# A change to a kernel

A Trainium2 kernel in Tile. Each change is traced through the code before it is run; then its result is given, and at the end why.

## The inputs

From the reference program:

~~~python
D_MODEL = 2048
BATCH = 1
SEQ = 256
DEPTH = 1
FOX_HEADS = 8
FOX_HD = 128
FOX_WIDTH = FOX_HEADS * FOX_HD
Q_BLOCK = 128
MLSTM_HEADS = 4
MLSTM_DQK = 128
MLSTM_DV = 256
MLSTM_QK_WIDTH = MLSTM_HEADS * MLSTM_DQK
MLSTM_V_WIDTH = MLSTM_HEADS * MLSTM_DV
MLSTM_CHUNK = 64
D_FF = 5632
CONV_W = 3
EPS = 1e-6
OFF_FQ = 0
OFF_FK = OFF_FQ + FOX_WIDTH
OFF_FV = OFF_FK + FOX_WIDTH
OFF_FF = OFF_FV + FOX_WIDTH
OFF_MQ = OFF_FF + FOX_HEADS
OFF_MK = OFF_MQ + MLSTM_QK_WIDTH
OFF_MV = OFF_MK + MLSTM_QK_WIDTH
OFF_MO = OFF_MV + MLSTM_V_WIDTH
OFF_MI = OFF_MO + MLSTM_V_WIDTH
OFF_MF = OFF_MI + MLSTM_HEADS
OFF_GA = OFF_MF + MLSTM_HEADS
OFF_GM = OFF_GA + D_MODEL
D_IN = OFF_GM + D_MODEL
kernel_name = "hybrid_fox_mlstm_convffn"
_drawn_inputs = setup_inputs
def setup_inputs(seed: int = 0) -> dict:
    key = jax.random.key(seed)
    ks = jax.random.split(key, 20)
    nrm = lambda k, shape, s: jax.random.normal(k, shape, jnp.float32) * s
    L = DEPTH
    return {
        "x": nrm(ks[0], (BATCH, SEQ, D_MODEL), 1.0),
        "norm1_g": 1.0 + nrm(ks[1], (L, D_MODEL), 0.1),
        "w_in": nrm(ks[2], (L, D_MODEL, D_IN), D_MODEL ** -0.5),
        "fox_f_bias": jnp.linspace(1.0, 4.0, FOX_HEADS, dtype=jnp.float32)[None] + nrm(ks[3], (L, FOX_HEADS), 0.1),
        "q_norm_g": 1.0 + nrm(ks[4], (L, FOX_HD), 0.1),
        "k_norm_g": 1.0 + nrm(ks[5], (L, FOX_HD), 0.1),
        "m_i_bias": nrm(ks[6], (L, MLSTM_HEADS), 0.1),
        "m_f_bias": jnp.linspace(3.0, 6.0, MLSTM_HEADS, dtype=jnp.float32)[None] + nrm(ks[7], (L, MLSTM_HEADS), 0.1),
        "m_norm_g": 1.0 + nrm(ks[8], (L, MLSTM_HEADS, MLSTM_DV), 0.1),
        "w_proj_a": nrm(ks[9], (L, FOX_WIDTH, D_MODEL), FOX_WIDTH ** -0.5),
        "w_proj_m": nrm(ks[10], (L, MLSTM_V_WIDTH, D_MODEL), MLSTM_V_WIDTH ** -0.5),
        "w_out": nrm(ks[11], (L, D_MODEL, D_MODEL), D_MODEL ** -0.5),
        "norm2_g": 1.0 + nrm(ks[12], (L, D_MODEL), 0.1),
        "w_up": nrm(ks[13], (L, D_MODEL, 2 * D_FF), D_MODEL ** -0.5),
        "conv_w": nrm(ks[14], (L, CONV_W, 2 * D_FF), CONV_W ** -0.5),
        "conv_b": nrm(ks[15], (L, 2 * D_FF), 0.02),
        "w_down": nrm(ks[16], (L, D_FF, D_MODEL), D_FF ** -0.5),
    }
def setup_inputs(seed=0):
    import zlib
    import numpy as np
    out = dict(_drawn_inputs(seed))
    spreads = {}
    factors = {'q_norm_g': 3.284, 'k_norm_g': 2.945, 'm_i_bias': 200.0, 'conv_b': 4.05}
    for name, (base, spread) in spreads.items():
        noise = np.random.default_rng([zlib.crc32(name.encode()), seed]).standard_normal(out[name].shape)
        drawn = base * np.exp(spread * noise) if base else spread * noise
        out[name] = __import__('jax').numpy.asarray(drawn.astype(out[name].dtype))
    for name, factor in factors.items():
        out[name] = (out[name] * factor).astype(out[name].dtype)
    return out
~~~

## The kernel

This version passes the check below. Parts that the changes do not touch are left out, as marked.

~~~python
from contextlib import ExitStack
import numpy as np
import concourse.bass as bass
import concourse.tile as tile
from concourse import mybir
from concourse._compat import with_exitstack
from concourse.masks import make_causal_mask, make_identity, make_upper_triangular
F32 = mybir.dt.float32
F32R = mybir.dt.float32r
BF16 = mybir.dt.bfloat16
AF = mybir.ActivationFunctionType
ALU = mybir.AluOpType
AX = mybir.AxisListType
P = 128
D = 2048
S = 256
KD = D // P
FH, FD = 8, 128
MH, MDK, MDV = 4, 128, 256
FOXW = FH * FD
MW = MH * MDV
DFF = 5632
NF = DFF // P
EPS = 1e-6
# ... lines 25 to 30 stand in the diff
CST = C_CONV + 2 * NF * 4
@with_exitstack
def trunk(ctx: ExitStack, tc: tile.TileContext, a):
    nc = tc.nc
    const = ctx.enter_context(tc.tile_pool(name="const", bufs=1))
    wpool = ctx.enter_context(tc.tile_pool(name="wpool", bufs=3))
    big = ctx.enter_context(tc.tile_pool(name="big", bufs=1))
    work = ctx.enter_context(tc.tile_pool(name="work", bufs=2))
    dram = ctx.enter_context(tc.tile_pool(name="dram", bufs=1, space=bass.MemoryType.DRAM))
    psacc = ctx.enter_context(tc.tile_pool(name="psacc", bufs=4, space=bass.MemoryType.PSUM))
    psaux = ctx.enter_context(tc.tile_pool(name="psaux", bufs=4, space=bass.MemoryType.PSUM))
    def acc_tile(name):
# ... lines 43 to 75 stand in the diff
        nc.sync.dma_start(raws[i][:, c], src[:, c])
    def split_sub(j):
        if j >= len(subs_of) or j in subs:
            return
# ... lines 80 to 92 stand in the diff
                src.rearrange("p (i c) -> p i c", i=2), ALU.subtract,
            )
        elif kind == "b21":
            src = raw[:, 1536:]
            nc.vector.tensor_tensor(sums[:, 1024:1536], raw[:, 1024:1536], sums[:, :512], ALU.subtract)
        elif kind == "t13":
            src = sums[:, :1024]
            nc.vector.tensor_tensor(sums[:, 1536:], raw[:, 1536:], sums[:, 1024:1536], ALU.subtract)
        else:
            src = sums[:, 1024:]
        wh = wpool.tile([P, 1024], F32R, tag="wh", bufs=3, name=f"wh{j}")
        wl = wpool.tile([P, 1024], F32R, tag="wl", bufs=3, name=f"wl{j}")
        nc.scalar.activation(wh[:, :n], src, AF.Copy)
        nc.vector.tensor_tensor(wl[:, :n], src, wh[:, :n].bitcast(F32), ALU.subtract)
        subs[j] = (wh[:, :n], wl[:, :n])
    state = {"sub": 0}
    def next_sub(ahead=2):
        j = state["sub"]
        state["sub"] = j + 1
        i = subs_of[j][0]
        for c in range(i, i + 3):
            load_chunk(c)
        for q in range(j, j + ahead):
            split_sub(q)
        return subs.pop(j)
    tasks = []
    def run_tasks(n):
        for _ in range(min(n, len(tasks))):
            tasks.pop(0)()
    def put(hi, lo, src, scale=None):
        if scale is None:
            nc.scalar.activation(hi, src, AF.Copy)
            nc.vector.tensor_tensor(lo, src, hi.bitcast(F32), ALU.subtract)
        else:
            nc.scalar.activation(hi, src, AF.Copy, scale=scale)
# ... lines 128 to 136 stand in the diff
        for tok in range(2):
            t = slice(tok * P, (tok + 1) * P)
            for o, w in zip(outs[tok], wh):
                mm(o, act[k][:, 1, t], w, first, False)
            for o, w in zip(outs[tok], wh):
                mm(o, act[k][:, 0, t], w, False, False)
            for o, w in zip(outs[tok], wl):
                mm(o, act[k][:, 0, t], w, False, last)
    def block_b(name, act, n_k, n, k0=0, per_chunk=1, pool=acc_tile):
        outs = [[pool(f"{name}_{tok}")[:, :n]] for tok in range(2)]
        for k in range(0, n_k, 2):
            wh, wl = next_sub()
            for q in range(2):
                ws = slice(q * n, (q + 1) * n)
                product_b(
                    outs, act, k0 + k + q, [wh[:, ws]], [wl[:, ws]],
                    k + q == 0, k + q == n_k - 1,
                )
            if k % 4 == 2:
                run_tasks(per_chunk)
        return [o[0] for o in outs]
    def products_a(z, act, ks, wh, wl, first, last):
        for q, k in enumerate(ks):
# ... lines 160 to 172 stand in the diff
        nc.vector.tensor_tensor(t, t, z[:, :S], ALU.add)
        return t
# ... lines 175 to 184 stand in the diff
    nc.vector.memset(warm, 0.0)
    ps_warm = aux_tile("ps_warm")
    for _ in range(9):
        nc.tensor.matmul(ps_warm, warm[:, :P], warm, start=True, stop=True)
    first = small("first", [P, 1], 1)
    nc.vector.memset(first, 0.0)
    nc.scalar.activation(first, first, AF.Square)
    ident = const.tile([P, P], F32, name="ident")
    make_identity(nc, ident)
# ... lines 194 to 211 left out
    for i in range(3):
        nc.gpsimd.affine_select(
            out=sel, in_=sel, compare_op=ALU.not_equal, fill=1.0, base=-32 * i,
            pattern=[[-1, FH], [0, P]], channel_multiplier=1,
# ... lines 216 to 228 left out
    rb = const.tile([P, S], F32, name="rb")
    r1, r2 = const.tile([P, 2], F32, name="r1"), const.tile([P, 2], F32, name="r2")
    def add_square(x, first):
        if first:
            nc.scalar.activation(sq, x, AF.Square)
            return
        t = scratch("t2", [P, S], tag="u1k", bufs=5)
        nc.scalar.activation(t, x, AF.Square)
        nc.gpsimd.tensor_tensor(sq, sq, t, ALU.add)
    def norm(r):
        ps = aux_tile("ps_norm")
        for tok in range(2):
            mm(ps[:, tok : tok + 1], sq[:, tok * P : (tok + 1) * P], ones[:, :1], True, True)
        v = small("v", [P, 2], 1)
        rsqrt_mean(r, ps[:, :2], D, v)
    def as_rows(r):
        dg = scratch("dg", [P, S], tag="u1k", bufs=5)
        for tok in range(2):
            nc.vector.tensor_scalar_mul(dg[:, tok * P : (tok + 1) * P], ident, r[:, tok : tok + 1])
# ... lines 248 to 254 stand in the diff
            r = r1[:, tok : tok + 1]
            if c0:
                nc.vector.scalar_tensor_tensor(
                    out=g16[:, tok, :], in0=z[tok][:, :NG], scalar=r, in1=rows, op0=ALU.mult,
                    op1=ALU.add,
                )
            nc.scalar.activation(og[:, tok, at : at + n - c0], z[tok][:, c0:n], AF.Sigmoid, scale=r)
    z = [[acc_tile(f"mog{c}_{tok}")[:, :n] for c, n in enumerate(MOG[:2])] for tok in range(2)]
    for k in range(KD):
# ... lines 264 to 274 stand in the diff
    at4 = const.tile([P, 2, MH], F32, name="at4")
    em = const.tile([P, 2, MH], F32, name="em")
    logf = const.tile([P, 2, 12], F32, name="logf")
    Fs = const.tile([P, 2, 12], F32, name="Fs")
    aT, rowM = small("aT", [MH, S], 1), small("rowM", [MH, S], 1)
    def gates_a():
        x = g16[:, :, :12]
        e, u, l, c = (small(n, [P, 2, 12], 1) for n in ("ge", "gu", "gl", "gc"))
        nc.vector.scalar_tensor_tensor(
            out=c, in0=x, scalar=-1.0, in1=x, op0=ALU.mult, op1=ALU.min
# ... lines 285 to 288 left out
        nc.vector.scalar_tensor_tensor(
            out=c, in0=u, scalar=-1.0, in1=e, op0=ALU.add, op1=ALU.subtract
# ... lines 291 to 297 left out
    def gates_b():
        ps = aux_tile("ps_F")
# ... lines 300 to 311 left out
        psn, psa = aux_tile("ps_nF"), aux_tile("ps_a")
        for tok in range(2):
            t = slice(tok * P, (tok + 1) * P)
            mm(psn[: 3 * 32, t], parts[:, tok].rearrange("p i h -> p (i h)"), ident, True, True)
            mm(psa[:MH, t], at4[:, tok, :], ident, True, True)
# ... lines 317 to 319 left out
    def gates_c():
        ps = aux_tile("ps_M")
        for tok in range(2):
            mm(ps[:, tok * MH : (tok + 1) * MH], rowM[:, tok * P : (tok + 1) * P],
               ident[:MH, :MH], True, True)
        bf16_parts([MT[32 * i : 32 * i + MH, :] for i in range(3)], rowM)
        m = small("m", [P, 2, MH], 1)
        nc.vector.tensor_tensor(
            m, Fs[:, :, FH:12], ps[:, : 2 * MH].rearrange("p (t h) -> p t h", h=MH), ALU.add
# ... lines 329 to 335 stand in the diff
    mv = big.tile([P, 2, MH, MDV + 2], F32, tag="mv", name="mv")
    nc.gpsimd.memset(mv[:, :, :, MDV:], 1.0)
    def transpose4(src, name):
        ps = aux_tile(name)
        for i in range(4):
            nc.tensor.transpose(ps[:, i * P : (i + 1) * P], src[:, i * P : (i + 1) * P], ident)
# ... lines 342 to 357 stand in the diff
                c.unsqueeze(2).to_broadcast([P, 4, FD]), ALU.mult,
            )
            def finish(tok=tok, qn=qn):
                ps = transpose4(qn, f"ps_{name}{b}{tok}")
                g = cst[:, gcol : gcol + 1]
                out = dst[:, 4 * b : 4 * b + 4, tok * P : (tok + 1) * P]
# ... lines 364 to 379 stand in the diff
        for q0, n, o in ((0, P, 0), (P, S, P)):
            out = ps[:, o : o + n]
            mm(out, qT[:, h, q0 : q0 + P], kT[:, h, :n], True, False)
            mm(out, sel[:, h, :], nFT[:, :n], False, False)
            mm(ps[:, o + q0 : o + q0 + P], identb, mask_qk, False, True)
        live["s", h] = ps
    def fox1(h):
        ps = live.pop(("s", h))
        p = scratch("p", [P, 512])
        nm, sm = small("nm", [P, 2]), small("sm", [P, 2])
        for i, sl in enumerate((slice(0, P), slice(P, P + S))):
            nc.vector.tensor_reduce(nm[:, i : i + 1], ps[:, sl], AX.X, ALU.max, negate=True)
            nc.scalar.activation(
                p[:, sl], ps[:, sl], AF.Exp, bias=nm[:, i : i + 1], accum_out=sm[:, i : i + 1]
            )
        nc.vector.reciprocal(sm, sm)
        for i, sl in enumerate((slice(0, P), slice(P, P + S))):
            nc.vector.tensor_scalar_mul(p[:, sl], p[:, sl], sm[:, i : i + 1])
        live["p", h] = p
    def fox2(h):
        p = live.pop(("p", h))
        ps = aux_tile(f"ps_t{h}")
        for i in range(3):
            nc.tensor.transpose(ps[:, i * P : (i + 1) * P], p[:, i * P : (i + 1) * P], ident)
        pT = scratch("pT", [P, 512])
        nc.vector.tensor_copy(pT[:, P : 2 * P], ps[:, P : 2 * P])
        nc.vector.tensor_copy(pT[:, 0:P], ps[:, 0:P])
        nc.vector.tensor_copy(pT[:, 2 * P : 3 * P], ps[:, 2 * P : 3 * P])
        live["pT", h] = pT
    def fox3(h):
        pT = live.pop(("pT", h))
        ps = aux_tile(f"ps_o{h}")
# ... lines 412 to 418 stand in the diff
                if 0 <= t - i < n:
                    tasks.append(lambda f=stages[i], h=t - i: f(h))
# ... lines 421 to 436 stand in the diff
        for s0, n, o in ((0, S, 0), (P, P, S)):
            mm(ps[:, o : o + n], mkT[:, h, s0 : s0 + P], mqT[:, h, s0 : s0 + n], True, True)
            mm(pm[:, o : o + n], sel[:, h, :], MT[:, s0 : s0 + n], True, False)
            mm(pm[:, o : o + P], identb, mask_st, False, True)
        live["ks", h] = (ps, pm)
    def ml1(h):
        ps, pm = live.pop(("ks", h))
        w = scratch("wt", [P, 512])
        for i, sl in enumerate((slice(0, S), slice(S, S + P))):
            nc.scalar.activation(
                w[:, sl], pm[:, sl], AF.Exp, bias=at4[:, i, h : h + 1], scale=-1.0
            )
        nc.vector.tensor_tensor(w[:, : S + P], w[:, : S + P], ps[:, : S + P], ALU.mult)
        live["wt", h] = w
    def ml2(h):
        w = live.pop(("wt", h))
        n = MDV + 2
# ... lines 454 to 458 left out
    def ml3(h):
# ... lines 460 to 462 left out
        for tok in range(2):
# ... lines 464 to 471 left out
        for tok in range(2):
            t = slice(tok, tok + 1)
            junk = junk_tile(MDV)
# ... lines 475 to 477 left out
        rsqrt_mean(c, ss, MDV, v)
        nc.vector.tensor_tensor(c, c, dn, ALU.mult)
        for tok in range(2):
            nc.vector.scalar_tensor_tensor(
                out=mo[:, tok * MDV : (tok + 1) * MDV], in0=out[tok][:, :MDV],
                scalar=c[:, tok : tok + 1], in1=og[:, tok, h * MDV : (h + 1) * MDV],
                op0=ALU.mult, op1=ALU.mult,
            )
        live["mo", h] = mo
    def ml4(h):
        mo = live.pop(("mo", h))
        ps = aux_tile(f"ps_mt{h}")
        for tok in range(2):
            for i in range(2):
                nc.tensor.transpose(
                    ps[:, i * S + tok * P : i * S + (tok + 1) * P],
# ... lines 494 to 567 stand in the diff
        nc.gpsimd.memset(u[:, :2], 0.0)
    def up_evac(f, z):
        u = ubuf[f % 3]
        t = halves_added(z)
        nc.vector.tensor_tensor(u[:, 2:], t, rb, ALU.mult)
        w = [cst[:, C_CONV + 4 * f + i : C_CONV + 4 * f + i + 1] for i in range(4)]
        t = scratch("t", [P, S], tag="u1k", bufs=5)
        nc.scalar.activation(t, u[:, 2:], AF.Identity, scale=w[2], bias=w[3])
        for i in (1, 0):
            nc.vector.scalar_tensor_tensor(
# ... lines 578 to 590 stand in the diff
                nc.scalar.activation(sg, t, AF.Silu)
        if j % 2 == 0:
            gv = scratch("gv", [P, 512])
        nc.vector.tensor_tensor(gv[:, (j % 2) * S : (j % 2 + 1) * S], sg, t, ALU.mult)
# ... lines 595 to 692 stand in the diff
def _blocks(w, n, kt=4):
    k, cols = w.shape
    w = w.reshape(k // (kt * P), kt, P, cols // n, n).transpose(3, 0, 2, 1, 4)
    return np.ascontiguousarray(w).reshape(-1, P, kt * n)
def _pairs(w):
    k, n = w.shape
    w = w.reshape(k // (2 * P), 2, P, n // 1024, 2, 512)[:, :, :, :, ::-1]
    return np.ascontiguousarray(w.transpose(3, 0, 2, 1, 4, 5)).reshape(-1, P, 2048)
def _layout(i):
    w_in = np.asarray(i["w_in"])[0]
    o = np.cumsum([0, FOXW, FOXW, FOXW, FH, MH * MDK, MH * MDK, MW, MW, MH, MH, D, D])
    part = [w_in[:, o[n] : o[n + 1]] for n in range(12)]
    fq, fk, fv, ff, mq, mk, mv, mo, mi, mf, ga, gm = part
    mog = np.concatenate([ff, mf, mi, mo], axis=1)
    x = np.asarray(i["x"])[0]
    kp = lambda v: np.asarray(v).reshape(-1, P).T
    w_up = np.asarray(i["w_up"])[0]
    halves = lambda w: np.stack(
        [w[..., :DFF].reshape(*w.shape[:-1], NF, P), w[..., DFF:].reshape(*w.shape[:-1], NF, P)],
        axis=-2,
    ).reshape(*w.shape[:-1], 2 * DFF)
    conv = np.concatenate([np.asarray(i["conv_w"])[0], np.asarray(i["conv_b"])], axis=0)
    conv = halves(conv).reshape(4, 2 * NF, P).transpose(2, 1, 0).reshape(P, -1)
    cst = np.concatenate(
        [kp(i["norm1_g"]), kp(i["norm2_g"]), kp(i["q_norm_g"]), kp(i["k_norm_g"]),
         kp(i["m_norm_g"]), conv], axis=1
    )
    rows = np.concatenate(
        [np.asarray(i[n]).reshape(1, -1) for n in ("fox_f_bias", "m_f_bias", "m_i_bias")],
        axis=1,
    )
    return {
        "x": x,
        "xT": x.reshape(S, KD, P).transpose(2, 1, 0),
        "cst": cst,
        "rows": rows,
        "w_mog0": _blocks(mog[:, : MOG[0] + MOG[1]], MOG[0] + MOG[1], kt=2),
        "w_mog1": _blocks(mog[:, MOG[0] + MOG[1] :], MOG[2]),
# ... lines 731 to 739 stand in the diff
def kernel(**inputs):
    import concourse.bacc as bacc
    from concourse.bass_utils import run_bass_kernel_spmd
    nc = bacc.Bacc("TRN2", target_bir_lowering=False, num_devices=1)
    arrays, aps = {}, {}
    for name, v in _layout(inputs).items():
        v = np.ascontiguousarray(v)
        arrays[f"in_{name}"] = v
        aps[name] = nc.dram_tensor(
            f"in_{name}", v.shape, mybir.dt.from_np(v.dtype), kind="ExternalInput"
        ).ap()
    aps["out"] = nc.dram_tensor("out_y", (S, D), F32, kind="ExternalOutput").ap()
# ... lines 752 to 754 left out
    return np.ascontiguousarray(r.results[0]["out_y"]).reshape(1, S, D)
~~~

## The check

Each version is built for the chip and then run in the instruction-level simulator with its race detector on. The run must end, and the outputs must be finite and agree with the reference within bounds. A version can fail by a data race, a semaphore race, a deadlock, NaN or inf, wrong values, a read of memory that it has not written, or a refusal by the build. The simulator fills memory that was never written with NaN and refuses most reads of bytes that still belong to an earlier tile. Tile gives a tile its slot at its first write; tiles of one tag take their slots in the order in which the code first writes them, while other ready work may be reordered; a deadlock over slots is found when the kernel is built.

## Change 1, to the kernel above

~~~diff
--- before.py
+++ after.py
@@ -25,6 +25,9 @@
 BIG = 1e30
 NG = 16
 MOG = (348, 346, 346)
+PLAIN = "p" * 8
+G_PAIRS = "pSpSpSpp"
+WO_PAIRS = "pSpSpppp"
 Y_PAIRS = "ppp" + "Sp" * 7 + "S" + "pppp"
 N_S = Y_PAIRS.count("S")
 C_G1, C_G2, C_QG, C_KG, C_MG, C_CONV = 0, 16, 32, 33, 34, 42
@@ -43,33 +46,43 @@
         return psacc.tile([P, 512], F32, tag="acc", name=name)
     def aux_tile(name):
         return psaux.tile([P, 512], F32, tag="aux", name=name)
+    def a8(name, shape, dtype=F32):
+        return big.tile([P, *shape], dtype, tag="a8", bufs=15, name=name)
     def scratch(name, shape, tag="w2k", bufs=4):
         return work.tile(shape, F32, tag=tag, bufs=bufs, name=name)
     def junk_tile(n):
-        return work.tile([P, MDV], BF16, tag="junk", bufs=1, name="junk")[:, :n]
+        return work.tile([P, 512], BF16, tag="junk", bufs=1, name="junk")[:, :n]
     def small(name, shape, bufs=4):
         return work.tile(shape, F32, tag=f"s_{name}", bufs=bufs, name=name)
     chunks, subs_of = [], []
     def add_chunk(ap, n, pieces=("whole", "whole")):
         subs_of.extend((len(chunks), i, kind) for i, kind in enumerate(pieces))
-        chunks.append((ap, n))
+        chunks.append((ap, n, ap.tensor.name))
     def add_b(ap, n):
         for i in range(ap.shape[0]):
             add_chunk(ap[i], 4 * n)
     for i in range(8):
         add_chunk(a["w_mog0"][i], 2 * (MOG[0] + MOG[1]))
     add_b(a["w_mog1"], MOG[2])
-    for name in ("w_fox", "w_mqk", "w_mv", "w_g", "w_p", "w_out", "w_up"):
+    def add_pairs(ap, patterns):
+        for i, kind in enumerate("".join(patterns)):
+            pieces = ("b", "b21", "t13", "t24") if kind == "S" else ("whole", "whole")
+            add_chunk(ap[i], 2048, pieces)
+    for name in ("w_fox", "w_mqk", "w_mv"):
         add_b(a[name], 512)
-    for i in range(a["w_dn"].shape[0]):
-        kind = Y_PAIRS[i % len(Y_PAIRS)]
-        add_chunk(a["w_dn"][i], 2048, ("b", "b21", "t13", "t24") if kind == "S" else ("whole", "whole"))
-    raws, subs = {}, {}
+    add_pairs(a["w_g"], [PLAIN] + [G_PAIRS] * 3)
+    add_b(a["w_p"], 512)
+    add_pairs(a["w_out"], [WO_PAIRS] * 2)
+    n = len(subs_of)
+    add_b(a["w_up"], 512)
+    subs_of[n + 1], subs_of[n + 2] = subs_of[n + 2], subs_of[n + 1]
+    add_pairs(a["w_dn"], [Y_PAIRS] * 2)
+    raws, subs, s_tiles = {}, {}, {"of": None}
     n_chunk = len(chunks)
     def load_chunk(i, part=None):
         if i >= n_chunk or (i in raws and part != 1):
             return
-        src, n = chunks[i]
+        src, n, _ = chunks[i]
         if i not in raws:
             raws[i] = wpool.tile([P, 2048], F32, tag="raw", bufs=3, name=f"raw{i}")
         c = slice(0, n) if part is None else slice(part * n // 2, (part + 1) * n // 2)
@@ -80,13 +93,17 @@
         i, s, kind = subs_of[j]
         load_chunk(i)
         if j < KD:
-            put(hT[j][:, 0, :], hT[j][:, 1, :], xT[:, j, :], cst[:, C_G1 + j : C_G1 + j + 1])
+            put(hT[j][:, 0, :], hT[j][:, 1, :], xT[j], cst[:, C_G1 + j : C_G1 + j + 1])
         n = 512 if kind == "b21" else chunks[i][1] // 2
-        raw = raws[i]
+        raw, sums = raws[i], s_tiles.get("sums")
         if kind == "whole":
             src = raw[:, s * n : (s + 1) * n]
         elif kind == "b":
             src = raw[:, 512:1536]
+            if s_tiles["of"] != chunks[i][2]:
+                s_tiles["of"] = chunks[i][2]
+                s_tiles["sums"] = a8(f"sums{i}", [2048])
+            sums = s_tiles["sums"]
             nc.vector.tensor_tensor(
                 sums[:, :1024].rearrange("p (i c) -> p i c", i=2),
                 raw[:, :512].unsqueeze(1).to_broadcast([P, 2, 512]),
@@ -128,9 +145,24 @@
             nc.vector.scalar_tensor_tensor(
                 out=lo, in0=src, scalar=scale, in1=hi.bitcast(F32), op0=ALU.mult, op1=ALU.subtract
             )
-    def operand(name):
-        ts = [big.tile([P, 4, 2, S], F32R, tag="a8", bufs=8, name=f"{name}{i}") for i in range(4)]
-        return [ts[k // 4][:, k % 4] for k in range(KD)]
+    def operand(name, n=KD):
+        ts = [a8(f"{name}{i}", [4, 2, S], F32R) for i in range((n + 3) // 4)]
+        return [ts[k // 4][:, k % 4] for k in range(n)], [
+            ts[m // 2][:, 2 * (m % 2) : 2 * (m % 2) + 2] for m in range(n // 2)
+        ]
+    def put_pair(pair, src):
+        put(pair[:, :, 0, :], pair[:, :, 1, :], src.rearrange("p (k s) -> p k s", k=2))
+    def put_sums(src, dst, keep):
+        a11, a21, a12, a22 = (src[:, i * P : (i + 1) * P] for i in range(4))
+        n = 4 if keep else 3
+        sv = scratch("sv", [P, n * P])
+        s2, s3, s4 = (sv[:, i * P : (i + 1) * P] for i in range(3))
+        s1 = sv[:, 3 * P :] if keep else a21
+        nc.vector.tensor_tensor(s3, a21, a11, ALU.subtract)
+        nc.vector.tensor_tensor(s1, a21, a22, ALU.add)
+        nc.vector.tensor_tensor(s2, s1, a11, ALU.subtract)
+        nc.vector.tensor_tensor(s4, a12, s2, ALU.subtract)
+        put(dst[0], dst[1], sv)
     def mm(out, lhsT, rhs, start, stop):
         nc.tensor.matmul(out, lhsT, rhs, start=start, stop=stop)
     def product_b(outs, act, k, wh, wl, first, last):
@@ -160,13 +192,87 @@
             ws = slice(q * P, (q + 1) * P)
             mm(z, wh[:, ws], act[k].rearrange("p l s -> p (l s)"), first and q == 0, False)
             mm(z[:, :S], wl[:, ws], act[k][:, 0, :], False, last and q == len(ks) - 1)
-    def block_a(name, act, tasks_per_sub=1):
-        z = acc_tile(name)
+    def half_a(z, act, s, tasks_per_sub=1):
+        wh, wl = next_sub()
+        products_a(z, act, range(8 * s, 8 * s + 8), wh, wl, s == 0, s == 1)
+        run_tasks(tasks_per_sub)
+    def block_a(name, act, pool=acc_tile):
+        z = pool(name)
         for s in range(2):
-            wh, wl = next_sub()
-            products_a(z, act, range(8 * s, 8 * s + 8), wh, wl, s == 0, s == 1)
-            run_tasks(tasks_per_sub)
+            half_a(z, act, s)
         return z
+    def s_block(name, pairs, s_ops, pattern, pools, dst, add=True, per_piece=0):
+        q = [[pools[0](f"{name}q{tok}{h}") for h in range(2)] for tok in range(2)]
+        ps, late, left = {}, [], pattern.count("S")
+        n_s = left
+        def prod(out, x, w, c, first, last):
+            wh, wl = w[0][:, c * 512 : (c + 1) * 512], w[1][:, c * 512 : (c + 1) * 512]
+            mm(out, x[1], wh, first, False)
+            mm(out, x[0], wh, False, False)
+            mm(out, x[0], wl, False, last)
+        def piece():
+            w = next_sub(3)
+            for _ in range(min(2, len(late))):
+                late.pop(0)()
+            run_tasks(per_piece)
+            return w
+        def tt(o, x, y):
+            late.append(lambda: nc.vector.tensor_tensor(o, x, y, ALU.add))
+        for m, kind in enumerate(pattern):
+            def op(i, tok):
+                t = slice(tok * P, (tok + 1) * P)
+                return pairs[m][:, i, 0, t], pairs[m][:, i, 1, t]
+            if kind == "p":
+                last = m == len(pattern) - 1
+                ws = [piece(), piece()] if last else []
+                todo = (
+                    [(i, tok, h) for h in range(2) for tok in range(2) for i in range(2)] if last
+                    else [(i, tok, h) for i in range(2) for h in range(2) for tok in range(2)]
+                )
+                for i, tok, h in todo:
+                    if i == len(ws):
+                        ws.append(piece())
+                    prod(q[tok][h], op(i, tok), ws[i], 1 - h, m == 0 and i == 0, last and i == 1)
+                continue
+            first, last = left == n_s, left == 1
+            left -= 1
+            if first:
+                ps = {i: pools[1](f"{name}p{i}") for i in (1, 5, 7, 6)}
+            s1, s2, s3, s4 = s_ops[m]
+            w = piece()
+            prod(ps[1], op(0, 0), w, 0, first, last)
+            prod(q[0][1], s4, w, 1, False, False)
+            prod(q[0][0], op(1, 0), piece(), 0, False, False)
+            w = piece()
+            prod(ps[5], s1, w, 0, first, last)
+            prod(ps[7], s3, w, 1, first, last)
+            w = piece()
+            prod(ps[6], s2, w, 0, first, last)
+            prod(q[1][0], op(1, 1), w, 1, False, False)
+            if not last:
+                continue
+            c11, c12, c21, c22 = (dst(tok, h) for tok in range(2) for h in range(2))
+            u2 = scratch("u2", [P, 512])
+            if add:
+                u3 = scratch("u3", [P, 512])
+                late.append(lambda: nc.scalar.activation(u2, ps[1], AF.Copy))
+                tt(c11, c11, ps[1])
+                tt(u2, u2, ps[6])
+                tt(u3, u2, ps[7])
+                tt(u2, u2, ps[5])
+                tt(c21, c21, u3)
+                tt(u3, u3, ps[5])
+                tt(c12, c12, u2)
+                tt(c22, c22, u3)
+            else:
+                late.append(lambda: nc.scalar.activation(c11, ps[1], AF.Copy))
+                tt(u2, c11, ps[6])
+                tt(c21, u2, ps[7])
+                tt(c12, u2, ps[5])
+                tt(c22, c21, ps[5])
+        for f in late:
+            f()
+        return q
     def halves_added(z):
         t = scratch("sum", [P, S], tag="u1k", bufs=5)
         nc.scalar.activation(t, z[:, S:], AF.Copy)
@@ -175,10 +281,13 @@
     cst = const.tile([P, CST], F32, name="cst")
     rows = const.tile([P, NG], F32, name="rows")
     nc.scalar.dma_start(cst[:, :C_CONV], a["cst"][:, :C_CONV])
-    xT = big.tile([P, KD, S], F32, tag="r16", bufs=3, name="xT")
-    hT = operand("hT")
+    xts = [a8(f"xT{i}", [8, S]) for i in range(2)]
+    xT = [xts[k // 8][:, k % 8] for k in range(KD)]
+    hT, _ = operand("hT")
     for i in range(8):
-        nc.sync.dma_start(xT[:, 2 * i : 2 * i + 2, :], a["xT"][:, 2 * i : 2 * i + 2, :])
+        nc.sync.dma_start(
+            xts[i // 4][:, 2 * (i % 4) : 2 * (i % 4) + 2, :], a["xT"][:, 2 * i : 2 * i + 2, :]
+        )
         load_chunk(i, 0)
         load_chunk(i, 1)
     warm = scratch("warm", [P, 512]).bitcast(BF16)[:, :512]
@@ -248,7 +357,7 @@
         ps = aux_tile("ps_rb")
         mm(ps[:, :S], ones, dg, True, True)
         nc.scalar.activation(rb, ps[:, :S], AF.Copy)
-    og = big.tile([P, 2, MW], F32, tag="og", name="og")
+    og = a8("og", [2, MW])
     g16 = const.tile([P, 2, NG], F32, name="g16")
     def gate_evac(z, n, at, c0):
         for tok in range(2):
@@ -264,11 +373,34 @@
         wh, wl = next_sub()
         cols = [slice(0, MOG[0]), slice(MOG[0], MOG[0] + MOG[1])]
         product_b(z, hT, k, [wh[:, c] for c in cols], [wl[:, c] for c in cols], k == 0, k == KD - 1)
-        add_square(xT[:, k, :], k == 0)
+        add_square(xT[k], k == 0)
     nc.gpsimd.dma_start(rows, a["rows"].partition_broadcast(P))
     nc.gpsimd.dma_start(cst[:, C_CONV:], a["cst"][:, C_CONV:])
+    hN, hN_pairs = operand("hN")
+    g_sums = [m for m, kind in enumerate(G_PAIRS) if kind == "S"]
+    g_ops = {}
+    def normalised(m):
+        v = scratch("hv", [P, 512])
+        for i in range(2):
+            k = 2 * m + i
+            nc.vector.scalar_tensor_tensor(
+                out=v[:, i * S : (i + 1) * S], in0=xT[k], scalar=cst[:, C_G1 + k : C_G1 + k + 1],
+                in1=rb, op0=ALU.mult, op1=ALU.mult,
+            )
+        put_pair(hN_pairs[m], v)
+        if m in g_sums:
+            i = g_sums.index(m)
+            if i % 2 == 0:
+                g_ops["tile"] = a8(f"gs{i}", [2, 2, 512], F32R)
+            t = g_ops["tile"][:, i % 2]
+            put_sums(v, (t[:, 0], t[:, 1]), True)
+            g_ops[m] = [
+                (t[:, 0, c * P : (c + 1) * P], t[:, 1, c * P : (c + 1) * P]) for c in (3, 0, 1, 2)
+            ]
     tasks.extend([lambda: norm(r1), lambda: as_rows(r1)])
-    z2 = block_b("mog2", hT, KD, MOG[2], pool=aux_tile)
+    tasks.extend([lambda m=m: normalised(m) for m in range(KD // 2)])
+    z2 = block_b("mog2", hT, KD, MOG[2], per_chunk=2, pool=aux_tile)
+    run_tasks(len(tasks))
     gate_evac([x[0] for x in z], MOG[0], 0, NG)
     gate_evac([x[1] for x in z], MOG[1], MOG[0] - NG, 0)
     gate_evac(z2, MOG[2], MOG[0] + MOG[1] - NG, 0)
@@ -329,7 +461,6 @@
         )
         nc.scalar.activation(em, m, AF.Exp, scale=-1.0)
     tasks.extend([gates_a, gates_b, gates_c])
-    a8 = lambda name, shape: big.tile([P, *shape], F32, tag="a8", bufs=8, name=name)
     qT, kT, fv = a8("qT", [FH, S]), a8("kT", [FH, S]), a8("fv", [2, FOXW])
     mqkT = a8("mqkT", [2, MH, S])
     mqT, mkT = mqkT[:, 0], mqkT[:, 1]
@@ -342,16 +473,14 @@
         return ps.rearrange("p (i s) -> p i s", i=4)
     def qk_evac(z, dst, b, gcol, scale, name):
         for tok in range(2):
-            r = r1[:, tok : tok + 1]
             ss, v, c = (small(n, [P, 4]) for n in ("qss", "qv", "qc"))
             for i in range(4):
                 junk = junk_tile(P)
                 nc.scalar.activation(
-                    junk, z[tok][:, i * P : (i + 1) * P], AF.Square, scale=r,
+                    junk, z[tok][:, i * P : (i + 1) * P], AF.Square,
                     accum_out=ss[:, i : i + 1],
                 )
             rsqrt_mean(c, ss, FD, v)
-            nc.vector.tensor_scalar_mul(c, c, r)
             qn = scratch("qn", [P, 512])
             nc.vector.tensor_tensor(
                 qn.rearrange("p (i d) -> p i d", i=4), z[tok].rearrange("p (i d) -> p i d", i=4),
@@ -364,16 +493,16 @@
                 nc.vector.tensor_scalar(out, ps, g, scale, ALU.mult, ALU.mult)
             tasks.append(finish)
     for b in range(2):
-        qk_evac(block_b(f"fq{b}", hT, KD, 512), qT, b, C_QG, FD**-0.5, "q")
+        qk_evac(block_b(f"fq{b}", hN, KD, 512), qT, b, C_QG, FD**-0.5, "q")
     for b in range(2):
-        qk_evac(block_b(f"fk{b}", hT, KD, 512), kT, b, C_KG, 1.0, "k")
+        qk_evac(block_b(f"fk{b}", hN, KD, 512), kT, b, C_KG, 1.0, "k")
     for b in range(2):
-        z = block_b(f"fv{b}", hT, KD, 512)
+        z = block_b(f"fv{b}", hN, KD, 512)
         for tok in range(2):
             nc.scalar.activation(
-                fv[:, tok, b * 512 : (b + 1) * 512], z[tok], AF.Copy, scale=r1[:, tok : tok + 1]
-            )
-    amT = big.tile([P, 16, S], F32, tag="r16", bufs=3, name="amT")
+                fv[:, tok, b * 512 : (b + 1) * 512], z[tok], AF.Copy
+            )
+    am, _ = operand("am")
     live = {}
     def fox0(h):
         ps = aux_tile(f"ps_s{h}")
@@ -412,7 +541,7 @@
         e = slice(h * FD, (h + 1) * FD)
         mm(ps[:, :S], fv[:, 0, e], pT[:, :S], True, False)
         mm(ps[:, P:S], fv[:, 1, e], pT[:, S : S + P], False, True)
-        nc.scalar.activation(amT[:, h, :], ps[:, :S], AF.Copy)
+        put(am[h][:, 0, :], am[h][:, 1, :], ps[:, :S])
     def pipelined(stages, n):
         for t in range(n + len(stages) - 1):
             for i in range(len(stages) - 1, -1, -1):
@@ -421,16 +550,18 @@
     pipelined((fox0, fox1, fox2, fox3), FH)
     for dst, scale, name in ((mqT, MDK**-0.5, "mq"), (mkT, 1.0, "mk")):
         for h in range(MH):
-            t = halves_added(block_a(f"{name}{h}", hT))
+            z = block_a(f"{name}{h}", hN)
+            t = scratch("sum", [P, S], tag="u1k", bufs=5)
+            nc.scalar.activation(t, z[:, S:], AF.Copy, scale=scale)
             nc.vector.scalar_tensor_tensor(
-                out=dst[:, h, :], in0=t, scalar=scale, in1=rb, op0=ALU.mult, op1=ALU.mult
+                out=dst[:, h, :], in0=z[:, :S], scalar=scale, in1=t, op0=ALU.mult, op1=ALU.add
             )
     for b in range(2):
-        z = block_b(f"mv{b}", hT, KD, 512, per_chunk=2)
+        z = block_b(f"mv{b}", hN, KD, 512, per_chunk=2)
         for tok in range(2):
             nc.scalar.activation(
                 mv[:, tok, 2 * b : 2 * b + 2, :MDV],
-                z[tok].rearrange("p (h e) -> p h e", h=2), AF.Copy, scale=r1[:, tok : tok + 1],
+                z[tok].rearrange("p (h e) -> p h e", h=2), AF.Copy,
             )
     def ml0(h):
         ps, pm = aux_tile(f"ps_ks{h}"), aux_tile(f"ps_km{h}")
@@ -494,74 +625,106 @@
                     mo[:, tok * MDV + i * P : tok * MDV + (i + 1) * P], ident,
                 )
         for i in range(2):
-            c = C_MG + 2 * h + i
-            nc.scalar.activation(
-                amT[:, FH + 2 * h + i, :], ps[:, i * S : (i + 1) * S], AF.Copy,
-                scale=cst[:, c : c + 1],
-            )
+            c, k = C_MG + 2 * h + i, FH + 2 * h + i
+            put(am[k][:, 0, :], am[k][:, 1, :], ps[:, i * S : (i + 1) * S], cst[:, c : c + 1])
     pipelined((ml0, ml1, ml2, ml3, ml4), MH)
     gates = []
-    for g in range(2):
-        gt = big.tile([P, KD, S], F32, tag="r16", bufs=3, name=f"gate{g}")
-        for j in range(KD):
-            t = halves_added(block_a(f"g{g}{j}", hT))
-            nc.vector.tensor_tensor(gt[:, j, :], t, rb, ALU.mult)
+    for b in range(4):
+        gt = a8(f"gate{b}", [2, 1024])
+        pools = (acc_tile, aux_tile) if b % 2 == 0 else (aux_tile, acc_tile)
+        dst = lambda tok, h, gt=gt: gt[:, tok, h * 512 : (h + 1) * 512]
+        q = s_block(f"g{b}", hN_pairs, g_ops, G_PAIRS if b else PLAIN, pools, dst, False, 2)
+        if b == 0:
+            run_tasks(len(tasks))
+        for h in range(2):
+            for tok in range(2):
+                v, z = dst(tok, h), q[tok][h]
+                if b:
+                    nc.vector.tensor_tensor(v, v, z, ALU.add)
+                nc.scalar.activation(v, v if b else z, AF.Sigmoid)
         gates.append(gt)
-    run_tasks(len(tasks))
-    am = operand("am")
-    for k in range(16):
-        put(am[k][:, 0, :], am[k][:, 1, :], amT[:, k, :])
-    for g in range(2):
-        for j in range(0, KD, 4):
-            v = gates[g][:, j : j + 4, :]
-            nc.scalar.activation(v, v, AF.Sigmoid)
-    mT = operand("mT")
-    for j in range(KD):
-        ms = []
+    mT, mT_pairs = operand("mT")
+    wo_sums = [m for m, kind in enumerate(WO_PAIRS) if kind == "S"]
+    wo_tile = a8("ws", [len(wo_sums), 2, 3 * P], F32R)
+    wo_ops = {}
+    def merged_pair(m, ms):
+        ps = (aux_tile if m < 6 else acc_tile)(f"ps_m{m}")
+        for i in range(2):
+            for tok in range(2):
+                c = (2 * m + i) % 4 * P
+                nc.tensor.transpose(
+                    ps[:, i * S + tok * P : i * S + (tok + 1) * P], ms[tok][:, c : c + P], ident
+                )
+        if m not in wo_sums:
+            put_pair(mT_pairs[m], ps)
+            return
+        v = scratch("mv", [P, 512])
+        nc.scalar.activation(v, ps, AF.Copy)
+        t = wo_tile[:, wo_sums.index(m)]
+        put_sums(v, (t[:, 0], t[:, 1]), False)
+        put_pair(mT_pairs[m], v)
+        wo_ops[m] = [(mT_pairs[m][:, 0, 0, P:], mT_pairs[m][:, 0, 1, P:])] + [
+            (t[:, 0, c * P : (c + 1) * P], t[:, 1, c * P : (c + 1) * P]) for c in range(3)
+        ]
+    for b in range(4):
+        if b % 2 == 0:
+            mg = a8(f"mg{b}", [2, 2, 512])
+        ms = [mg[:, b % 2, tok] for tok in range(2)]
+        c = slice(b % 2 * 512, (b % 2 + 1) * 512)
         for g in range(2):
-            z = acc_tile(f"p{g}{j}")
-            wh, wl = next_sub()
-            products_a(z, am, range(8 * g, 8 * g + 8), wh, wl, True, True)
-            t = halves_added(z)
-            nc.vector.tensor_tensor(t, t, gates[g][:, j, :], ALU.mult)
-            ms.append(t)
-        nc.gpsimd.tensor_tensor(ms[0], ms[0], ms[1], ALU.add)
-        put(mT[j][:, 0, :], mT[j][:, 1, :], ms[0])
-    x2 = big.tile([P, 2, D], F32, tag="r16", bufs=3, name="x2")
+            z = block_b(f"p{g}{b}", am, 8, 512, k0=8 * g)
+            for tok in range(2):
+                gt = gates[2 * g + b // 2][:, tok, c]
+                if g == 0:
+                    nc.vector.tensor_tensor(ms[tok], z[tok], gt, ALU.mult)
+                else:
+                    t = scratch("mt", [P, 512])
+                    nc.vector.tensor_tensor(t, z[tok], gt, ALU.mult)
+                    nc.vector.tensor_tensor(ms[tok], ms[tok], t, ALU.add)
+        tasks.extend([lambda m=m, ms=ms: merged_pair(m, ms) for m in (2 * b, 2 * b + 1)])
+    x2 = [a8(f"x2{tok}", [D]) for tok in range(2)]
     xs = dram.tile([P, 2, D], F32, name="xs")
     for tok in range(2):
-        nc.gpsimd.dma_start(x2[:, tok, :], a["x"][tok * P : (tok + 1) * P, :])
-    h2 = operand("h2")
+        nc.gpsimd.dma_start(x2[tok], a["x"][tok * P : (tok + 1) * P, :])
+    h2, _ = operand("h2")
     ss2 = const.tile([P, 2, 4], F32, name="ss2")
     def transposed(k):
-        ps = aux_tile(f"ps_h{k}")
+        ps = (aux_tile if k < KD // 2 else acc_tile)(f"ps_h{k}")
         for i in range(2):
             for tok in range(2):
                 nc.tensor.transpose(
                     ps[:, i * S + tok * P : i * S + (tok + 1) * P],
-                    x2[:, tok, (k + i) * P : (k + i + 1) * P], ident,
+                    x2[tok][:, (k + i) * P : (k + i + 1) * P], ident,
                 )
         for i in range(2):
             c = C_G2 + k + i
             put(h2[k + i][:, 0, :], h2[k + i][:, 1, :], ps[:, i * S : (i + 1) * S], cst[:, c : c + 1])
-    for b in range(4):
-        z = block_b(f"wo{b}", mT, KD, 512)
-        cols = slice(b * 512, (b + 1) * 512)
-        for tok in range(2):
-            v = x2[:, tok, cols]
-            nc.vector.tensor_tensor(v, v, z[tok], ALU.add)
-            junk = work.tile([P, 512], BF16, tag="junk2", bufs=1, name="junk2")
-            nc.scalar.activation(junk, v, AF.Square, accum_out=ss2[:, tok, b : b + 1])
-        nc.gpsimd.dma_start(xs[:, :, cols], x2[:, :, cols])
-        tasks.extend([lambda k=4 * b: transposed(k), lambda k=4 * b + 2: transposed(k)])
+    for b in range(2):
+        pools = (aux_tile, acc_tile) if b == 0 else (acc_tile, aux_tile)
+        dst = lambda tok, h, b=b: x2[tok][:, b * 1024 + h * 512 : b * 1024 + (h + 1) * 512]
+        if b == 1:
+            late_tasks = list(tasks)
+            tasks.clear()
+        q = s_block(f"wo{b}", mT_pairs, wo_ops, WO_PAIRS, pools, dst, True, 1 - b)
+        if b == 1:
+            for f in late_tasks:
+                f()
+        for h in range(2):
+            for tok in range(2):
+                v = dst(tok, h)
+                nc.vector.tensor_tensor(v, v, q[tok][h], ALU.add)
+                junk = junk_tile(512)
+                c = 2 * b + h
+                nc.scalar.activation(junk, v, AF.Square, accum_out=ss2[:, tok, c : c + 1])
+        for tok in range(2):
+            c = slice(b * 1024, (b + 1) * 1024)
+            nc.gpsimd.dma_start(xs[:, tok, c], x2[tok][:, c])
+        tasks.extend([lambda k=k: transposed(k) for k in range(8 * b, 8 * b + 8, 2)])
     def norm2():
         ss, v = small("ss", [P, 2], 1), small("v", [P, 2], 1)
         nc.vector.tensor_reduce(ss, ss2, AX.X, ALU.add)
         rsqrt_mean(r2, ss, D, v)
-    g_pairs = []
-    for n, tag, bufs in ((2, "a8", 8),) * 4 + ((4, "r16", 3),) * 3 + ((2, "og", 1),):
-        t = big.tile([P, n, 2, 512], F32R, tag=tag, bufs=bufs, name=f"ghl{len(g_pairs)}")
-        g_pairs += [t[:, i] for i in range(n)]
+    g_tiles, g_pairs = operand("ghl", NF)
     s_dram = dram.tile([P, N_S * 6 * P], F32R, name="s_dram")
     ubuf = [const.tile([P, S + 2], F32, name=f"u{i}") for i in range(3)]
     for u in ubuf:
@@ -578,13 +741,16 @@
                 out=t, in0=u[:, i : i + S], scalar=w[i], in1=t, op0=ALU.mult, op1=ALU.add
             )
         return t
-    ups = [block_a("up0", h2, 2)]
+    ups = [aux_tile(f"up{i}") for i in range(2)]
+    half_a(ups[0], h2, 0, 2)
     tasks.extend([norm2, lambda: as_rows(r2)])
-    ups.append(block_a("up1", h2))
+    half_a(ups[1], h2, 0, 2)
+    half_a(ups[0], h2, 1)
+    half_a(ups[1], h2, 1)
     n_s = 0
     for j in range(NF):
         for i in range(2):
-            z = ups[i] if j == 0 else block_a(f"up{2 * j + i}", h2)
+            z = ups[i] if j == 0 else block_a(f"up{2 * j + i}", h2, aux_tile)
             t = up_evac(2 * j + i, z)
             if i == 0:
                 sg = scratch("sg", [P, S], tag="u1k", bufs=5)
@@ -595,98 +761,35 @@
         if j % 2 == 0:
             continue
         m = j // 2
-        a11, a21, a12, a22 = (gv[:, i * P : (i + 1) * P] for i in range(4))
         if Y_PAIRS[m] == "S":
-            sv = scratch("sv", [P, 3 * P])
-            s2, s3, s4 = (sv[:, i * P : (i + 1) * P] for i in range(3))
-            nc.vector.tensor_tensor(s3, a21, a11, ALU.subtract)
-            nc.vector.tensor_tensor(a21, a21, a22, ALU.add)
-            nc.vector.tensor_tensor(s2, a21, a11, ALU.subtract)
-            nc.vector.tensor_tensor(s4, a12, s2, ALU.subtract)
             se = big.tile([P, 2, 3 * P], F32R, tag="mv", name=f"se{m}")
-            put(se[:, 0], se[:, 1], sv)
+            put_sums(gv, (se[:, 0], se[:, 1]), False)
             nc.gpsimd.dma_start(
                 s_dram[:, n_s * 6 * P : (n_s + 1) * 6 * P], se.rearrange("p l c -> p (l c)")
             )
             n_s += 1
-        put(g_pairs[m][:, 0], g_pairs[m][:, 1], gv)
-    sums = a8("sums", [2048])
-    s_blocks = []
+        put_pair(g_pairs[m], gv)
+    blocks = []
     for i in range(N_S * 6 // 16):
-        t = big.tile([P, 16 * P], F32R, tag="a8", bufs=8, name=f"s_ops{i}")
+        t = a8(f"s_ops{i}", [16 * P], F32R)
         nc.gpsimd.dma_start(t, s_dram[:, i * 16 * P : (i + 1) * 16 * P])
-        s_blocks += [t[:, q * P : (q + 1) * P] for q in range(16)]
-    def prod(out, x, wh, wl, first, last):
-        hi, lo = x
-        mm(out, lo, wh, first, False)
-        mm(out, hi, wh, False, False)
-        mm(out, hi, wl, False, last)
+        blocks += [t[:, q * P : (q + 1) * P] for q in range(16)]
+    y_ops = {}
+    for i, m in enumerate(m for m, kind in enumerate(Y_PAIRS) if kind == "S"):
+        g = g_pairs[m]
+        y_ops[m] = [(g[:, 0, 0, P:], g[:, 0, 1, P:])] + [
+            (blocks[6 * i + c], blocks[6 * i + 3 + c]) for c in range(3)
+        ]
     for b in range(2):
-        pools = (aux_tile, acc_tile) if b == 0 else (acc_tile, aux_tile)
-        q = [[pools[0](f"q{b}{tok}{h}") for h in range(2)] for tok in range(2)]
-        ps = {}
+        pools = (acc_tile, aux_tile) if b == 0 else (aux_tile, acc_tile)
         xr = big.tile([P, 2, 1024], F32, tag="mv", name=f"xr{b}")
         c0 = b * 1024
         nc.gpsimd.dma_start(xr, xs[:, :, c0 : c0 + 1024])
-        left = N_S
-        for m, kind in enumerate(Y_PAIRS):
-            def op(i, tok):
-                c = slice(i * S + tok * P, i * S + (tok + 1) * P)
-                return g_pairs[m][:, 0, c], g_pairs[m][:, 1, c]
-            first, last = m == 0, m == len(Y_PAIRS) - 1
-            if kind == "p":
-                ws = []
-                for i in range(2):
-                    wh, wl = next_sub(3)
-                    ws.append((wh, wl))
-                    if last:
-                        continue
-                    for h in range(2):
-                        c = slice((1 - h) * 512, (2 - h) * 512)
-                        for tok in range(2):
-                            prod(q[tok][h], op(i, tok), wh[:, c], wl[:, c], first and i == 0, False)
-                if last:
-                    for tok in range(2):
-                        for h in range(2):
-                            c = slice((1 - h) * 512, (2 - h) * 512)
-                            for i in range(2):
-                                wh, wl = ws[i]
-                                prod(q[tok][h], op(i, tok), wh[:, c], wl[:, c], False, i == 1)
-                continue
-            first, last = left == N_S, left == 1
-            if first:
-                ps = {i: pools[1](f"p{b}{i}") for i in (1, 5, 7, 6)}
-            n = N_S - left
-            s2, s3, s4 = ((s_blocks[6 * n + i], s_blocks[6 * n + 3 + i]) for i in range(3))
-            left -= 1
-            def two(todo):
-                wh, wl = next_sub(3)
-                for i, (o, x, f, l) in enumerate(todo):
-                    c = slice(i * 512, (i + 1) * 512)
-                    prod(o, x, wh[:, c], wl[:, c], f, l)
-            two([(ps[1], op(0, 0), first, last), (q[0][1], s4, False, False)])
-            two([(q[0][0], op(1, 0), False, False)])
-            two([(ps[5], op(0, 1), first, last), (ps[7], s3, first, last)])
-            two([(ps[6], s2, first, last), (q[1][0], op(1, 1), False, False)])
-            if not last:
-                continue
-            x11, x12, x21, x22 = (
-                xr[:, tok, h * 512 : (h + 1) * 512] for tok in range(2) for h in range(2)
-            )
-            u2, u3 = scratch("u2", [P, 512]), scratch("u3", [P, 512])
-            add = lambda o, x, y: nc.vector.tensor_tensor(o, x, y, ALU.add)
-            nc.scalar.activation(u2, ps[1], AF.Copy)
-            add(x11, x11, ps[1])
-            add(u2, u2, ps[6])
-            add(u3, u2, ps[7])
-            add(u2, u2, ps[5])
-            add(x12, x12, u2)
-            add(x21, x21, u3)
-            add(u3, u3, ps[5])
-            add(x22, x22, u3)
-        for tok in range(2):
-            for h in range(2):
-                v = xr[:, tok, h * 512 : (h + 1) * 512]
+        dst = lambda tok, h, xr=xr: xr[:, tok, h * 512 : (h + 1) * 512]
+        q = s_block(f"y{b}", g_pairs, y_ops, Y_PAIRS, pools, dst)
+        for h in range(2):
+            for tok in range(2):
+                v = dst(tok, h)
                 nc.vector.tensor_tensor(v, v, q[tok][h], ALU.add)
                 c = c0 + h * 512
                 nc.sync.dma_start(a["out"][tok * P : (tok + 1) * P, c : c + 512], v)
@@ -731,9 +834,9 @@
         "w_fox": _blocks(np.concatenate([fq, fk, fv], axis=1), 512),
         "w_mqk": _blocks(np.concatenate([mq, mk], axis=1), P, kt=KD),
         "w_mv": _blocks(mv, 512),
-        "w_g": _blocks(np.concatenate([ga, gm], axis=1), P, kt=KD),
-        "w_p": _blocks(np.concatenate([i["w_proj_a"][0], i["w_proj_m"][0]], axis=0), P, kt=KD),
-        "w_out": _blocks(np.asarray(i["w_out"])[0], 512),
+        "w_g": _pairs(np.concatenate([ga, gm], axis=1)),
+        "w_p": _blocks(np.concatenate([i["w_proj_a"][0], i["w_proj_m"][0]], axis=0), 512),
+        "w_out": _pairs(np.asarray(i["w_out"])[0]),
         "w_up": _blocks(halves(w_up), P, kt=KD),
         "w_dn": _pairs(np.asarray(i["w_down"])[0]),
     }
~~~

### Trace

1. The hunks in order:
- Patterns `PLAIN`, `G_PAIRS`, `WO_PAIRS`.
- `a8` tag raised to 15 slots of 8 KiB; `junk` widened; chunks carry a tensor name; `add_pairs` for w_g, w_out, w_dn; two `subs_of` entries swapped.
- `split_sub`: `sums` becomes one a8 tile per weight.
- `operand` returns pairs; `put_pair` and `put_sums` are new.
- `half_a` and `s_block` (q in one PSUM pool, p's in the other, deferred `late` adds).
- xT becomes two tiles; og becomes a8.
- hN holds normalised activations, with `normalised` tasks.
- q, k, v and mLSTM projections read hN and lose r1/rb; `am` is written directly.
- Gates, merge, w_out, up start and w_down are rewritten; w_g, w_p and w_out get new layouts.

2. Space. The old `a8` 8×8, `r16` 3×16 and `og` 8 KiB make 120 KiB; the new 15×8 KiB makes 120. `junk` plus `junk2` were 512+1024 bytes and are now 1024. There is no growth.

3. Can a8 run out of slots? In first-write order:
- xT 2 and hT 4; then hN 4 and gs 2 during mog2 (12 live); og 13.
- xT and hT end with mog2 and its tasks, freeing 6. qT, kT, fv, mqkT and am 4 give hN4+og1+gs2+4+4 = 15, exactly full.
- gate0 needs qT, kT or fv free. Fox has 32 tasks: mq/mk run 16, mv runs 4×2×2 = 16, so fox is done. gate0, sums and gates 1-3 replace qT, kT, fv, mqkT and og. ml's 20 tasks fit in g0's 32 runs, with `run_tasks(len(tasks))` before the first gate write.
- Merge: hN4, gs2 and sums are free (7). am4, gates4, mg0, mT0, ws, mT1, mg2, mT2 come to 14 at most. x2 then takes the one left over and a gate or am slot, freed without needing x2.
- Up: h2 4 plus ghl 11 = 15. s_ops 3 (8·6/16) plus sums 1 replace h2's four after the last up matmul.
No first write waits on something that waits on it.

4. Is PSUM able to lock? mog holds 4 acc, and mog2 2 aux plus norm and rb 2 aux = 4. g0 holds 4 acc with no S, leaving the aux for the ml tasks. Lines 454-462 are left out, so the pool of the ml2/ml3 tiles is not shown. g1 takes q from aux and p's from acc, after g0's evacuation frees acc. wo0 has q in aux; pairs 6 and 7 use acc by `(aux_tile if m < 6 else acc_tile)` and run at pieces 0 and 1, before the first S at m=1 writes four acc. wo1 has q in acc and p's in aux; `late_tasks` follow with k<8 in aux, after the flush of `late`. Transposes 8..14 use acc after the evacuation. up0 and up1 take two aux, norm2 and as_rows one each: four.

5. Does the swap break order? Pieces become A0, B0, A1, B1; the calls are up0/0, up1/0, up0/1, up1/1, a match. At B0, `load_chunk` reaches B+2 while A still has A1 to split: four raws on three slots. That load waits for A's last read, and A1's split needs no sync DMA issued later, so it drains. In the last pair, `ws = [piece(), piece()]` splits j+3 while j is held; the matmuls of j and j+1 need only tiles already written, so PE proceeds and frees the slot.

6. Are tasks finished before their data is read? First `half_a` reads h2[0..7], written by `late_tasks`. Its two tasks do k=8 and 10; the second half runs 12 and 14; then norm2, then as_rows. h2[8..15] are written before `half_a(ups[0], h2, 1)`, and rb before `up_evac`. For wo_ops, each p block runs tasks twice (k=2, 6), so pairs 1 and 3 are built long before wo0. g_ops come from mog2's tasks: 10 queued, 8 run, the rest by `run_tasks(len(tasks))`.

7. Layouts. `_pairs` gives block, pair, i, reversed h: w_g 4×8 = 32 chunks, patterns 8+24 = 32; w_out 16 = 2×8; w_dn 2×22 with len(Y_PAIRS) = 3+14+1+4 = 22. w_p through `_blocks(…,512)` gives per column block four chunks of four k-tiles; `block_b(p{g}{b}, k0=8*g)` takes two per g, b outside. gates[2g+b//2], columns b%2: ga in blocks 0-1, gm in 2-3. All agree.

8. Winograd operands. With `keep`, sv is s2, s3, s4, s1 and the index list (3,0,1,2) yields s1..s4. Without it, a21 becomes s1 in place, and `put_pair` afterwards stores s1 at [:,0,·,P:], which wo_ops names first. hN's pairs are stored with a21 intact, as PLAIN needs. Products match the old `two` lists: ps1·op(0,0), q01·s4, q00·op(1,0), ps5·s1, ps7·s3, ps6·s2, q10·op(1,1). Without add, c21 = u2+p7, c12 = u2+p5, c22 = c21+p5, equal to the add form. Five or nine late adds against 4 or 8 remaining pieces at two each all fit, and the rest is flushed.

9. `sums`: t13 reads sums[1024:1536] written by b21 of the same chunk, and b rewrites per chunk; wh/wl copies are made at once. The name test makes one tile per weight, allocated by the first b before any reader.

10. Scaling. hN = x·g·rb, so dropping r1 in q, k, v, mv is consistent; mog still uses hT with r. mq: copy of z[S:]·scale, then z[:S]·scale + t, correct. am takes the same values as amT did.

11. Engine rules. The PSUM page of the Trainium skill allows one PSUM tensor input per VectorE instruction; each new one (`ps[6]`, `z[:, :S]`, `z[tok]`, `q[tok][h]`) has a single PSUM input. GpSimd gets only DMA from the new lines. Each accumulation tile is its own bank, so start flags do not clear a neighbour.

12. Weighing: no fault is found in the printed lines. The riskiest accesses are the a8 first writes at exactly 15 live tiles (am, gates, ghl). The gates' close on the ends of qT/kT/fv by the 32 fox runs and of og/mqkT by g0's 32 runs. What remains is the left-out ml2/ml3 pool choice. The forecast is a pass.

Verdict before the run: it passes the check (chance of passing: 82 in 100).

### Result

The version passed the check. It also gave the right result on a Trainium2 chip.

## Why change 1 passed

A near version deadlocked:

~~~text
DeadlockException: Deadlock detected!
Tile ps_m7_4837 (needed by I-4838, InstMatmult from kernel.py::655) is waiting for a slot of tag 'aux' of pool 'psaux' (bufs=4); all of that tag's slots are held by wo0q00_4797, wo0q01_4798, wo0q10_4799, wo0q11_4800.
Tile wh241_5161 (needed by I-5163, InstActivation from kernel.py::122) is waiting for a slot of tag 'wh' of pool 'wpool' (bufs=3); all of that tag's slots are held by wh236_5056, wh237_5073, wh240_5144.
Tile raw112_5221 (needed by I-5222, InstDMACopy from kernel.py::89) is waiting for a slot of tag 'raw' of pool 'wpool' (bufs=3); all of that tag's slots are held by raw109_5089, raw110_5141, raw111_5181.
[cut]
~~~

From that version to this one:

~~~diff
--- before.py
+++ after.py
@@ -649,5 +649,5 @@
     wo_ops = {}
     def merged_pair(m, ms):
-        ps = aux_tile(f"ps_m{m}")
+        ps = (aux_tile if m < 6 else acc_tile)(f"ps_m{m}")
         for i in range(2):
             for tok in range(2):
~~~

The near version broke at the hand-over from the merge to `wo0`. Tasks for pairs 6 and 7 are queued after the last `p` blocks, so they run inside `s_block("wo0", ...)`, whose `q` tiles come from `aux_tile`.

`wo0` starts with a "p" pair. Its first `piece()` runs task 6 before any `q` is written. Then four `prod` targets take all four aux slots, and the second `piece()` runs task 7. Those `q` tiles are released only after the block's last adds, and the block's last products need `mT_pairs[7]`, which task 7 writes.

The line `ps = (aux_tile if m < 6 else acc_tile)(f"ps_m{m}")` puts task 7 in the other pool. Acc there holds no `wo0` tile until the first "S" pair writes `ps`.

The near version has `aux_tile` at that line. Its message says `ps_m7_4837` waits for tag `aux`, all held by `wo0q00`, `wo0q01`, `wo0q10`, `wo0q11`. `ps_m6` is not named, which fits its earlier write. The `wh241` and `raw112` waits are likely downstream. The rule, that a slot goes out at the first write and that first writes of one tag keep code order, is Tile's; the build found the cycle, so that version gave no program for a chip.

The trace in hindsight. Step 4 decided it: it placed pairs 6 and 7 in acc at pieces 0 and 1, before `ps` takes four acc slots, which is the near version's fault closed.

Step 4 is false in "norm2 and as_rows one each: four": `norm2` opens no aux tile in its printed body, so the count is three.

Step 12 ranks "The riskiest accesses are the a8 first writes"; the near run shows that the aux slots at `wo0` were at least as close to failing.

Step 4 left the pools of `ml2` and `ml3` open, since those lines are left out; the pass settles that they do not deadlock here.

To carry over. When deferred tasks run inside a block that holds every slot of a PSUM tag, check for each task whether its tile's first write comes after those slots are taken, and whether the block needs the task's result before it can release them.
